# A change to a kernel

A Trainium2 kernel in raw Bass. Each change is traced through the code before it is run; then its result is given, and at the end why.

## The inputs

From the reference program:

~~~python
D_MODEL = 1024
BATCH = 1
SEQ = 512
DEPTH = 2
GRID_W = 64
CTX_LEN = 256
N_MIXERS = 2
EXPAND = 2
D_BRANCH = EXPAND * D_MODEL
FNET_GROUPS = 8
FNET_GROUP_DIM = D_BRANCH // FNET_GROUPS
RET_QK_DIM = 256
RET_HEADS = D_MODEL // RET_QK_DIM
RET_V_DIM = D_BRANCH // RET_HEADS
RET_CHUNK = 128
RET_IN_DIM = 2 * RET_HEADS * RET_QK_DIM + 2 * D_BRANCH
ROPE_BASE = 10000.0
EPS = 1e-6
N_FNET_LAYERS = (DEPTH + 1) // 2
N_RET_LAYERS = DEPTH // 2
kernel_name = 'hybrid_fnet_retention_dit_trunk'
_drawn_inputs = setup_inputs
def setup_inputs(seed: int = 0) -> dict:
    key = jax.random.key(seed)
    ks = jax.random.split(key, 16)
    f32 = jnp.float32
    nrm = lambda k, s: jax.random.normal(k, s, f32)
    return {
        'x': nrm(ks[0], (BATCH, SEQ, D_MODEL)),
        'c': nrm(ks[1], (BATCH, D_MODEL)),
        'ctx': nrm(ks[2], (BATCH, CTX_LEN, D_MODEL)),
        'c_ctx': nrm(ks[3], (D_MODEL,)),
        'norm_g': 1.0 + 0.02 * nrm(ks[4], (DEPTH, D_MODEL)),
        'ada_w': nrm(ks[5], (DEPTH, D_MODEL, 3 * D_MODEL)) * (0.5 * D_MODEL ** -0.5),
        'ada_b': 0.01 * nrm(ks[6], (DEPTH, 3 * D_MODEL)),
        'fnet_w_in': nrm(ks[7], (N_FNET_LAYERS, D_MODEL, 2 * D_BRANCH)) * D_MODEL ** -0.5,
        'fnet_w_out': nrm(ks[8], (N_FNET_LAYERS, D_BRANCH, D_MODEL)) * D_BRANCH ** -0.5,
        'ret_w_in': nrm(ks[9], (N_RET_LAYERS, D_MODEL, RET_IN_DIM)) * D_MODEL ** -0.5,
        'ret_w_out': nrm(ks[10], (N_RET_LAYERS, D_BRANCH, D_MODEL)) * D_BRANCH ** -0.5,
        'ret_decay': (-5.0 - jnp.arange(RET_HEADS, dtype=f32))[None, None, :]
                     + 0.1 * nrm(ks[11], (N_RET_LAYERS, 2, RET_HEADS)),
        'final_g': 1.0 + 0.02 * nrm(ks[12], (D_MODEL,)),
    }
def setup_inputs(seed=0):
    import zlib
    import numpy as np
    out = dict(_drawn_inputs(seed))
    spreads = {}
    factors = {'norm_g': 6.865, 'ada_b': 4.977, 'final_g': 2.888}
    for name, (base, spread) in spreads.items():
        noise = np.random.default_rng([zlib.crc32(name.encode()), seed]).standard_normal(out[name].shape)
        drawn = base * np.exp(spread * noise) if base else spread * noise
        out[name] = __import__('jax').numpy.asarray(drawn.astype(out[name].dtype))
    for name, factor in factors.items():
        out[name] = (out[name] * factor).astype(out[name].dtype)
    return out
~~~

## The kernel

This version passes the check below. Parts that the changes do not touch are left out, as marked.

~~~python
from contextlib import ExitStack
import numpy as np
import concourse.bass as bass
from concourse import mybir
F32 = mybir.dt.float32
F32R = mybir.dt.float32r
I32 = mybir.dt.int32
ALU = mybir.AluOpType
ACT = mybir.ActivationFunctionType
P = 128
D = 1024
KT = D // P
LAT, CTX = 512, 256
TOK = LAT + CTX
TT = TOK // P
DB = 2048
FT = DB // P
GROUPS, GDIM = 8, 256
HEADS, QK, DV = 4, 256, 512
# ... lines 20 to 30 left out
SLOT_Z = SLOT_U + 2 * (GROUPS - 1)
Z_PER = 6
SLOT_OUT0 = SLOT_Z + Z_PER * GROUPS
SLOT_HEAD = SLOT_OUT0 + 2 * KT
HEAD_PER = 12
SLOT_OUT1 = SLOT_HEAD + HEAD_PER * HEADS
SLOTS = SLOT_OUT1 + 2 * KT
RAW_BUFS = 3
CHUNKS = 4 + GROUPS
V_BANK = (0, 2, 3, 4, 5, 1)
POOL_TILES = 3
DONE0 = 4
SPLIT0 = 6
PHASES = {
# ... lines 45 to 51 left out
def raw_at(phase, n):
    _, bufs, first, before = PHASES[phase]
# ... lines 54 to 83 left out
def build(nc, x_lat, x_ctx, x_rows, small_in, decay_in, stream, tables_in, rope_in, out):
    ctx = ExitStack()
    with ctx:
        def sb(name, shape, dt=F32):
            return ctx.enter_context(nc.sbuf_tensor(name, shape, dt))
        def sem(name):
            return ctx.enter_context(nc.semaphore(name))
# ... lines 91 to 95 left out
        xreg = sb("xreg", [P, 2 * KT * NF])
        gate = sb("gate", [P, FT * TOK])
        raw = sb("raw", [P, RAW_BUFS, SLOT])
        small = sb("small", [P, 88])
        csf = sb("csf", [P, 2 * KT])
        mod_t = sb("mod_t", [P, 4 * CHUNKS, 4])
        mod0 = sb("mod0", [P, 16, 2])
# ... lines 103 to 108 stand in the diff
        dki = sb("dki", [P, 8], I32)
        dist = sb("dist", [P, 512 + NF])
        banks = ctx.enter_context(nc.psum_tensor("banks", [P, 8 * 512], F32))
        def bank(b, n=512, off=0, parts=P):
            return banks[0:parts, 512 * b + off:512 * b + off + n]
# ... lines 114 to 117 left out
        h_hi = hreg[:, 0:KT * TOK].rearrange("p (k t) -> p k t", k=KT)
        h_lo = hreg[:, KT * TOK:2 * KT * TOK].rearrange("p (k t) -> p k t", k=KT)
        xl, xc = xreg[:, 0:KT * LAT], xreg[:, KT * LAT:KT * TOK]
        TAIL = 8192
        sq_t = gate[:, TAIL:TAIL + 2 * TOK].rearrange("p (b n) -> p b n", b=2)
        cos_t = gate[:, TAIL + 1536:TAIL + 2048]
# ... lines 124 to 129 stand in the diff
        x3 = xl.rearrange("p (k t) -> p k t", k=KT)
        xc3 = xc.rearrange("p (k t) -> p k t", k=KT)
        x_tok = gate[:, 0:TT * D].rearrange("p (t n) -> p t n", t=TT)
        xs = [hreg[:, TT * D * i:TT * D * (i + 1)].rearrange("p (t n) -> p t n", t=TT)
              for i in range(2)]
        xf = gate[:, TT * D:2 * TT * D].rearrange("p (k n) -> p k n", k=KT)
# ... lines 136 to 142 stand in the diff
        tables = [wreg[:, TABLE_COLS * i:TABLE_COLS * (i + 1)] for i in range(2)]
        at = [0]
        def take(a, b):
            v = wreg[:, at[0]:at[0] + a * b].rearrange("p (a b) -> p a b", a=a)
# ... lines 147 to 160 left out
        tok_ss, tok_rstd = dist[:, TOK:TOK + TT], dist[:, TOK + 8:TOK + 8 + TT]
        shift0 = dist[:, TOK + 16:TOK + 32].rearrange("p (k v) -> p k v", v=2)
        q_f = gate[:, TT * D + P + 2 * TOK:TT * D + P + 2 * TOK + NF]
        def g0(kk, part):
# ... lines 165 to 171 left out
        def g1(kk, part):
# ... lines 173 to 188 left out
        g_final = small[:, 32:40]
# ... lines 190 to 193 left out
        s_x = [sem(f"x_tokens_in{i}") for i in range(TT)]
        s_raw = [sem(f"raw_in{i}") for i in range(RAW_BUFS)]
        s_xt, s_rope, s_out = sem("x_columns_in"), sem("rope_in"), sem("out_stored")
        s_xl2, s_xc2 = sem("xl_again"), sem("xc_again")
        s_row = sem("nyq_row_in")
        ones_set, ident4_set, ident_set = sem("ones_set"), sem("ident4_set"), sem("ident_set")
        eps_set = sem("eps_set")
        hi_done, split_done, slot_done = sem("hi_done"), sem("split_done"), sem("slot_done")
# ... lines 202 to 205 left out
        tok_sq, tok_root, tok_rstd_done = sem("tok_sq_done"), sem("tok_root_done"), sem("tok_rstd")
# ... lines 207 to 211 left out
        hf_hi, hf_lo = sem("h_transform_hi"), sem("h_transform_lo")
# ... lines 213 to 215 left out
        u_done, q_copied, ds_done = sem("u_done"), sem("q_copied"), sem("ds_done")
        nyq_mm, nyq_vec = sem("nyq_mm"), sem("nyq_vec")
        z_done, gated = sem("z_done"), sem("gated")
        ghi, glo = sem("g_hi_done"), sem("g_lo_done")
# ... lines 220 to 225 stand in the diff
        step, rest_done, ln_done = sem("vector_step"), sem("rest_done"), sem("ln_done")
        turned, summed = sem("turned"), sem("turn_summed")
        qkhi, qklo = sem("qk_hi_done"), sem("qk_lo_done")
        z1_done, vhi, vlo = sem("z1_done"), sem("v_hi_done"), sem("v_lo_done")
# ... lines 230 to 237 left out
        gained, out_vec, out_pool = sem("gained"), sem("out_vec"), sem("out_pool")
        block = ctx.enter_context(nc.Block())
        @block.sync
        def _(sp):
            def load(phase, n, t):
                bufs = PHASES[phase][1]
                buf = raw_at(phase, n)[0]
                sp.wait_ge(split_done, 2 * t + (2 - 2 * bufs + SPLIT0))
                sp.dma_start(raw[:, buf, :], stream[t]).then_inc(s_raw[buf], 16)
            sp.dma_start(small[:, :], small_in).then_inc(s_small, 16)
            sp.dma_start(dk[:, 0, :], decay_in.partition_broadcast(P)).then_inc(s_decay, 16)
            sp.dma_start(xreg[:, 0:FEAT_COLS], tables_in[:, 0:FEAT_COLS]).then_inc(s_feat, 16)
            for t in range(2):
                load("start", t, t)
            for t in range(TT):
# ... lines 253 to 255 left out
                sp.dma_start(x_tok[:, t, :], x_rows[t]).then_inc(s_x[t], 16)
# ... lines 257 to 264 left out
            with sp.Fori(0, KT) as j:
                for n in range(2):
                    load("out0", n, 2 * j + (SLOT_OUT0 + n))
            with sp.Fori(0, HEADS) as h:
                for n in range(HEAD_PER):
                    load("head", n, HEAD_PER * h + (SLOT_HEAD + n))
# ... lines 271 to 285 stand in the diff
            def link(instruction):
                steps[0] += 1
                instruction.then_inc(pool_step, 1)
                pool.wait_ge(pool_step, steps[0])
            def decay_first():
                d = [dk[:, i, :] for i in range(10)]
                tt = lambda o, a, b, op: link(pool.tensor_tensor(o, a, b, op))
# ... lines 293 to 309 left out
                pool.tensor_scalar(d[7], d[3], -1.0, 1.0, ALU.mult, ALU.add).then_inc(rest_done, 1)
# ... lines 311 to 329 left out
            pool.memset(ones[:, :], 1.0).then_inc(ones_set, 1)
            pool.memset(ident4[:, :], 0.0).then_inc(ident4_set, 1)
            pool.wait_ge(ident4_set, 1)
            pool.affine_select(out=ident4[:, :], in_=ident4[:, :], compare_op=ALU.not_equal,
                               fill=1.0, base=0, pattern=[[-1, 4]],
# ... lines 335 to 341 left out
            pool.wait_ge(xs_lo, TT)
            pool.dma_start(tmp_t[:, :, 0:LAT],
                           x_lat.rearrange("p (k t) -> p k t", k=KT)).then_inc(s_xt, 16)
            pool.dma_start(tmp_t[:, :, LAT:TOK],
                           x_ctx.rearrange("p (k t) -> p k t", k=KT)).then_inc(s_xt, 16)
            def nyquist_weights(g):
                pool.wait_ge(wf_lo, KT * g + KT)
                for part in range(2):
# ... lines 350 to 359 stand in the diff
            pool.wait_ge(rstd_row, 1)
            for k in range(KT):
                pool.tensor_tensor(tmp_t[:, k, :], tmp_t[:, k, :], rstd0, ALU.mult).then_inc(x_normed, 1)
                pool.wait_ge(x_normed, k + 1)
                for v, (a, b) in enumerate(((0, LAT), (LAT, TOK))):
                    pool.tensor_scalar(tmp_t[:, k, a:b], tmp_t[:, k, a:b], amul[:, 0, k, v:v + 1],
                                       mod0[:, k, v:v + 1], ALU.mult, ALU.add).then_inc(h_made, 1)
# ... lines 367 to 397 left out
            pool.wait_ge(glo, FT)
            pool.dma_start(gate[:, TAIL + 1536:TAIL + 2560], rope_in).then_inc(s_rope, 16)
            pool.wait_ge(rstd_done, 1)
# ... lines 401 to 404 left out
            pool.wait_ge(rstd_done, 2)
# ... lines 406 to 409 left out
            def norm_head(h):
                for i in range(1, 4):
# ... lines 412 to 414 left out
                    pool.tensor_tensor(head_rstd, head_rstd, p_f[:, i % 2, :],
                                       ALU.add).then_inc(oacc, 1)
# ... lines 417 to 421 left out
            def head(h, first):
                if not first:
                    norm_head(h - 1)
                def sums(n):
# ... lines 426 to 428 left out
                    pool.tensor_tensor(turn[2], turn[2], turn[3], ALU.add).then_inc(summed, 1)
                sums(0)
                if not first:
                    gate_head(h - 1)
                sums(1)
            head(0, True)
            with pool.Fori(1, HEADS) as h:
# ... lines 436 to 446 stand in the diff
                buf, landed = raw_at(phase, n)
                act.wait_ge(s_raw[buf], raw_step(phase, per) * i + landed if per else landed)
                for a in range(2):
                    c = slice(a * SLOT // 2, (a + 1) * SLOT // 2)
                    act.wait_ge(slot_done, 2 * t + (a + 1 - 4 + DONE0))
                    act.activation(ring[:, n % 2, 0, c], raw[:, buf, c], ACT.Copy).then_inc(hi_done, 1)
            def wf_hi_tiles(g, s):
                for r in range(4 * s, 4 * s + 4):
                    act.wait_ge(wf_mm, KT * g + r + 1)
                    act.activation(wf[0][:, r, :], bank(4 + r % 4, WCOLS), ACT.Copy).then_inc(wf_hi, 1)
            act.wait_ge(s_small, 16)
            act.activation(csf[:, :], small[:, 0:16], ACT.Silu).then_inc(csf_done, 1)
            act.wait_ge(s_feat, 16)
            act.activation(tables[0][:, 0:FEAT_COLS], xreg[:, 0:FEAT_COLS],
                           ACT.Copy).then_inc(tab_hi, 1)
            hi("start", 0, 0)
            hi("start", 1, 1)
            def x_root(t):
# ... lines 465 to 470 left out
                act.activation(tok_rstd[:, t:t + 1], tok_ss[:, t:t + 1], ACT.Sqrt, scale=1.0 / D,
                               bias=eps[:, :]).then_inc(tok_root, 1)
# ... lines 473 to 477 left out
            for t in range(2, TT):
                x_root(t)
                if t > 3:
                    act.wait_ge(tok_rstd_done, t)
                    act.activation(xs[0][:, t - 1, :], x_tok[:, t - 1, :], ACT.Copy,
                                   scale=tok_rstd[:, t - 1:t]).then_inc(xs_hi_act, 1)
            hi("start", 2, 2)
            hi("start", 3, 3)
            for k in range(KT):
                act.wait_ge(dft_done, k + 1)
                b = bank(2 * (k % 2) + 1)
                for dst, src, n in ((NF, 0, HALF - 2), (HALF, LAT // 2, CHALF),
                                    (NF + HALF - 2, LAT // 2 + CHALF, CHALF - 2)):
                    act.activation(xf[:, k, dst:dst + n], b[:, src:src + n],
                                   ACT.Copy).then_inc(sine_out, 1)
# ... lines 493 to 500 left out
            for k in range(KT):
                for v, kind, a, src, n in TRANSFORM_PARTS:
                    act.activation(hf[0][kind][:, k, a:a + n], xf[:, k, src:src + n], ACT.Copy,
                                   scale=amul[:, 0, k, v:v + 1]).then_inc(hf_hi, 1)
# ... lines 505 to 520 left out
            act.activation(rstd0, banks[:, 2 * 512:2 * 512 + TOK], ACT.Copy).then_inc(rstd_row, 1)
# ... lines 522 to 526 left out
            for k in range(KT):
                act.wait_ge(h_made, 2 * k + 2)
                act.activation(h_hi[:, k, :], tmp_t[:, k, :], ACT.Copy).then_inc(hhi_done, 1)
            def g_hi(kk):
                act.wait_ge(gated, 8 * (kk // 2) + 8)
                act.activation(g0(kk, 0), gate0[:, kk, :], ACT.Copy).then_inc(ghi, 1)
            def gates(jj, q, split=None, last=False):
# ... lines 534 to 544 left out
                if split is not None:
                    act.wait_ge(gated, 8 * split + 8)
                    for half in range(2):
                        act.activation(g0_hi_at(2 * split + half), one(gate0, 2 * split + half),
                                       ACT.Copy).then_inc(ghi, 1)
# ... lines 550 to 557 left out
                g_hi(kk)
            hi("out0", 2, SLOT_OUT0 + 2)
            hi("out0", 3, SLOT_OUT0 + 3)
            g_hi(14)
# ... lines 562 to 569 stand in the diff
                    act.activation(one(tmp_t[:, :, a:b], m), one(x, m), ACT.Copy,
                                   scale=one(amul[:, 1, :, v:v + 1], m)).then_inc(scaled, 1)
            act.wait_ge(mods, 2)
            act.wait_ge(glo, FT)
            x1_tile(0, 0)
            x1_tile(1, 1)
            with act.Fori(1, 3) as jj:
                for q in range(2):
                    hi("out0", 4 + 2 * q + 2 - 4, 4 * jj + (SLOT_OUT0 + 2 * q + 2), jj, 4)
                    hi("out0", 4 + 2 * q + 3 - 4, 4 * jj + (SLOT_OUT0 + 2 * q + 3), jj, 4)
                    x1_tile(2 * jj + q, q)
            hi("out0", 14, SLOT_OUT0 + 14)
# ... lines 582 to 594 stand in the diff
                else:
# ... lines 596 to 605 stand in the diff
                for i in range(4):
                    act.wait_ge(pv_done, 6 * h + 6)
                    if i == 3:
                        act.wait_ge(oacc, 3 * h + 1)
                    dst = head_rstd if i == 0 else p_f[:, i % 2, :]
                    act.activation(dst, bank(2 + i), ACT.Square).then_inc(osq, 1)
            def o_root(h):
                act.wait_ge(oss, h + 1)
                act.activation(head_rstd, bank(6), ACT.Sqrt, scale=1.0 / DV,
                               bias=eps[:, :]).then_inc(oroot, 1)
            def g1_hi(kk):
# ... lines 617 to 620 left out
                act.activation(g1(kk, 0), gate1[:, kk, :], ACT.Copy).then_inc(ghi, 1)
            def head(h, first=False, last=False):
                def used(s):
# ... lines 624 to 627 left out
                def turned_hi(n, dst):
                    for i in range(2):
                        act.wait_ge(summed, 4 * h + 2 * n + i + 1)
                        act.activation(dst[:, i, 0:LAT], turn[2 * i],
                                       ACT.Copy).then_inc(qkhi, 1)
# ... lines 633 to 645 left out
                act.activation(k_s[0][:, 0, LAT:TOK], bank(3, CTX), ACT.Copy).then_inc(qkhi, 1)
                act.activation(k_s[0][:, 1, LAT:TOK], bank(5, CTX), ACT.Copy).then_inc(qkhi, 1)
# ... lines 648 to 659 left out
                for t in range(TT):
                    act.activation(v_s[0][:, t, :], bank(V_BANK[t]), ACT.Copy).then_inc(vhi, 1)
                if last:
                    act.wait_ge(ogated, 12)
                for t in range(TT):
# ... lines 665 to 670 left out
                    act.activation(p_s[0][:, t % 2, :], p_f[:, t % 2, :],
                                   ACT.Copy).then_inc(phi, 1)
# ... lines 673 to 681 left out
            act.activation(dk[:, 1, 0:1], eps[:, :], ACT.Sqrt).then_inc(warm, 1)
# ... lines 683 to 692 left out
            def x2_sq(m, q):
                act.wait_ge(x1_done, m + (2 * KT + 1 + 4))
                act.wait_ge(acc_done, m + (2 * KT + 4))
                act.activation(sq_t[:, q, 0:LAT], one(x3, m), ACT.Square).then_inc(sq_done, 1)
            x2_sq(0, 0)
            x2_sq(1, 1)
            with act.Fori(1, 3) as jj:
                for q in range(2):
                    hi("out1", 2 * q + 2, 4 * jj + (SLOT_OUT1 + 2 * q + 2), jj, 4)
                    hi("out1", 2 * q + 3, 4 * jj + (SLOT_OUT1 + 2 * q + 3), jj, 4)
                    x2_sq(2 * jj + q, q)
            hi("out1", 14, SLOT_OUT1 + 14)
            hi("out1", 15, SLOT_OUT1 + 15)
            x2_sq(6, 0)
            for m in range(POOL_TILES):
# ... lines 708 to 717 stand in the diff
            def link(instruction):
                steps[0] += 1
                instruction.then_inc(step, 1)
                dve.wait_ge(step, steps[0])
            def lo(phase, n, t):
                buf = raw_at(phase, n)[0]
                for a in range(2):
                    c = slice(a * SLOT // 2, (a + 1) * SLOT // 2)
                    dve.wait_ge(hi_done, 2 * t + (a + 1))
                    dve.tensor_tensor(ring[:, n % 2, 1, c], raw[:, buf, c],
                                      f32(ring[:, n % 2, 0, c]), ALU.subtract).then_inc(split_done, 1)
# ... lines 729 to 737 left out
            def copy_rows(c, used):
                dve.wait_ge(slot_done, 2 * used + (2 + DONE0))
                dve.wait_ge(rows_tr, c + 1)
                dve.tensor_copy(rows, bank(7, parts=4)).then_inc(rows_done, 1)
# ... lines 742 to 751 left out
            def multiplier(layer, scale):
                g = g_norm[layer].unsqueeze(2).to_broadcast([P, KT, 2])
                link(dve.tensor_scalar(scale, scale, 1.0, 0.0, ALU.add, ALU.add))
                dve.tensor_tensor(amul[:, layer, :, :], scale, g, ALU.mult).then_inc(mods, 1)
# ... lines 756 to 758 left out
            dve.sem_inc(x1_done, 4)
            dve.sem_inc(acc_done, 3)
            dve.memset(eps[:, :], EPS).then_inc(eps_set, 1)
# ... lines 762 to 830 left out
            for k in range(KT):
                for v, kind, a, src, size in TRANSFORM_PARTS:
                    n += 1
                    dve.wait_ge(hf_hi, n)
                    dve.scalar_tensor_tensor(out=hf[1][kind][:, k, a:a + size],
# ... lines 836 to 838 left out
                                             op1=ALU.subtract).then_inc(hf_lo, 1)
# ... lines 840 to 846 left out
            def u_group(g, n, phase):
                sum_diff(g)
                wf_lo_tiles(g + 1, 0)
                lo(phase, n, 2 * g + (SLOT_U + 2))
# ... lines 851 to 858 stand in the diff
                u_group(g, 0, "u")
            u_group(GROUPS - 2, 0, "z")
            sum_diff(GROUPS - 1)
            dve.wait_ge(nyq_mm, 1)
            dve.tensor_copy(nyq_p, bank(2, NF, parts=GROUPS)).then_inc(nyq_vec, 1)
# ... lines 864 to 867 left out
            def gates(jj, q, split=None, first=False, last=False):
# ... lines 869 to 878 left out
                if split is not None:
                    for half in range(2):
                        kk = 2 * split + half
                        dve.wait_ge(ghi, kk + 1)
                        dve.tensor_tensor(g0_lo_at(kk), one(gate0, kk), f32(g0_hi_at(kk)),
                                          ALU.subtract).then_inc(glo, 1)
# ... lines 885 to 891 left out
            def g_lo(kk):
                dve.wait_ge(ghi, kk + 1)
                dve.tensor_tensor(g0(kk, 1), gate0[:, kk, :], f32(g0(kk, 0)),
                                  ALU.subtract).then_inc(glo, 1)
# ... lines 896 to 902 left out
            multiplier(1, mod1[:, 2 * KT:3 * KT, :])
            g_lo(14)
            g_lo(15)
            lo("out0", 4, SLOT_OUT0 + 4)
            lo("out0", 5, SLOT_OUT0 + 5)
            dve.wait_ge(glo, FT)
# ... lines 909 to 922 stand in the diff
                                      ALU.add).then_inc(acc_done, 1)
            for m in range(2):
                x1_tile(m, (bank(m), bank(2, CTX, CTX * m)), SLOT_OUT0 + 3)
            for m in range(2):
                x1_squares(m, m)
            with dve.Fori(1, 3) as jj:
                for q in range(2):
                    lo("out0", 2 * q + 2, 4 * jj + (SLOT_OUT0 + 2 * q + 2))
                    lo("out0", 2 * q + 3, 4 * jj + (SLOT_OUT0 + 2 * q + 3))
# ... lines 932 to 953 stand in the diff
                dve.scalar_tensor_tensor(out=h_lo[:, k, a:b], in0=tmp_t[:, k, a:b],
                                         scalar=mod1[:, 8 + k, v:v + 1], in1=f32(h_hi[:, k, a:b]),
                                         op0=ALU.add, op1=ALU.subtract).then_inc(hlo_done, 1)
# ... lines 957 to 965 stand in the diff
                h1_low(k, 1, LAT, TOK)
            def o_rstd(h):
                dve.wait_ge(oroot, h + 1)
                dve.reciprocal(head_rstd, head_rstd).then_inc(orstd, 1)
            def o_norm(h, first, end):
# ... lines 971 to 976 left out
            def last_norm():
                dve.wait_ge(orstd, HEADS)
                for i in range(4):
                    if i == 2:
                        dve.wait_ge(ogated, FT - 3)
# ... lines 982 to 985 left out
                    if i % 2:
                        dve.wait_ge(onorm, FT - 3 + i)
                        dve.tensor_tensor(gate1[:, FT - 4 + i, :], gate1[:, FT - 4 + i, :],
                                          p_f[:, 1, :], ALU.mult).then_inc(vec_gated, 1)
            def g1_lo(kk):
                dve.wait_ge(ghi, FT + kk + 1)
                dve.tensor_tensor(g1(kk, 1), gate1[:, kk, :], f32(g1(kk, 0)),
                                  ALU.subtract).then_inc(glo, 1)
            def head(h, first=False, last=False):
                lf, nlb = dk[:, 9, bass.ds(h, 1)], dk[:, 8, bass.ds(h + 4, 1)]
                def used(s):
# ... lines 997 to 1000 left out
                def turns(n, a, b):
                    for dst, src, w in ((0, a, cos_t), (1, b, sin_t), (2, a, sin_t), (3, b, cos_t)):
                        dve.tensor_tensor(turn[dst], bank(src), w, ALU.mult).then_inc(turned, 1)
                def part_lo(n, dst, src):
                    dve.wait_ge(qkhi, 6 * h + n)
                    dve.tensor_tensor(dst[1], src, f32(dst[0]), ALU.subtract).then_inc(qklo, 1)
# ... lines 1007 to 1095 left out
            dve.wait_ge(ogated, FT - 2)
            dve.wait_ge(vec_gated, 2)
            dve.memset(acc_t[:, 0:LAT], 0.0).then_inc(acc_done, 1)
            def x2_tile(m, b, used):
                dve.wait_ge(slot_done, 2 * used + (2 + DONE0))
                dve.scalar_tensor_tensor(out=one(x3, m), in0=bank(b),
                                         scalar=one(mod1[:, :, 0:1], m + 24), in1=one(x3, m),
                                         op0=ALU.mult, op1=ALU.add).then_inc(x1_done, 1)
            def x2_squares(m, q):
                dve.wait_ge(sq_done, m + (2 * KT + 1))
                dve.wait_ge(acc_done, m + (2 * KT + 5))
                dve.tensor_tensor(acc_t[:, 0:LAT], acc_t[:, 0:LAT], sq_t[:, q, 0:LAT],
                                  ALU.add).then_inc(acc_done, 1)
            for m in range(2):
                x2_tile(m, m, SLOT_OUT1 + 3)
            for m in range(2):
                x2_squares(m, m)
            with dve.Fori(1, 3) as jj:
                for q in range(2):
                    lo("out1", 2 * q + 2, 4 * jj + (SLOT_OUT1 + 2 * q + 2))
# ... lines 1116 to 1134 stand in the diff
                pe.matmul(out, left[0], right[0], start=start, stop=False)
                pe.matmul(out, left[0], right[1], start=False, stop=False)
                return pe.matmul(out, left[1], right[0], start=False, stop=stop)
            def split(t, half):
                pe.wait_ge(split_done, 2 * t + (half + 1 + SPLIT0))
            def part_of(par, col, n=P):
                return tuple(ring[:, par, part, col:col + n] for part in range(2))
            def h_part(k, a, b):
                return h_hi[:, k, a:b], h_lo[:, k, a:b]
            def project(par, t, chunks):
                for half in range(2):
# ... lines 1146 to 1149 left out
                    last.then_inc(slot_done, 1)
            def group_ends(shared, i, tile):
                return (not shared or i == 0 or tile == 0), (not shared or i == 0 or tile == 1)
            def project_pair(t, chunks, ready=None, between=None, shared=False, middle=None):
                for k in range(KT):
# ... lines 1155 to 1165 left out
                    if k % 2:
                        last.then_inc(slot_done, 1)
                    if k == KT // 2 and between is not None:
                        between()
            def both_chunks(lat, ctx_out):
                return (0, LAT, lat), (LAT, TOK, ctx_out)
            def transform_weights(g, t):
                for r in range(KT):
# ... lines 1174 to 1182 left out
                    if r % 4 == 3:
                        pe.sem_inc(slot_done, 2)
# ... lines 1185 to 1287 left out
            def out_pair(t, chunks, g, ready, between=None, shared=False):
                for kk in range(FT):
                    if kk % 2 == 0:
                        split(t + kk // 4, kk // 2 % 2)
                    pe.wait_ge(glo, ready + kk + 1)
# ... lines 1293 to 1298 left out
                    if kk % 2:
                        last.then_inc(slot_done, 1)
                    if kk == 3 and between is not None:
                        between()
            def out_tile(t, chunks, g):
                for kk in range(FT):
                    if kk % 4 == 0:
                        split(t + kk // 8, kk // 4 % 2)
                    for a, b, o in chunks:
                        last = mm3(o, part_of(kk // 8, P * (kk % 8)),
                                   (g(kk, 0)[:, a:b], g(kk, 1)[:, a:b]), kk == 0, kk == FT - 1)
                    if kk % 4 == 3:
                        last.then_inc(slot_done, 1)
            pe.wait_ge(z_done, 4 * GROUPS + 4)
            out_pair(SLOT_OUT0, [both_chunks(bank(i), bank(2, CTX, CTX * i)) for i in range(2)],
                     g0, 0, between=lambda: turn_rows(CHUNKS - 1), shared=True)
            pe.wait_ge(z_done, 4 * GROUPS + 8)
# ... lines 1316 to 1334 stand in the diff
                    project(s % 2, at(s), ((0, LAT, bank(b)),))
# ... lines 1336 to 1343 stand in the diff
                    pe.wait_ge(pf_done, 6 * h)
                    lat_pair(0, 0, 1, between=lambda: o_sum(h - 1))
                    pe.wait_ge(oroot, h)
                lat_pair(2, 7, 6)
                if first:
# ... lines 1349 to 1357 left out
                for s in range(7, 11):
                    for i in range(2):
# ... lines 1360 to 1364 left out
                        last.then_inc(slot_done, 1)
# ... lines 1366 to 1394 left out
            with pe.Fori(1, HEADS) as h:
                head(h)
            pe.wait_ge(vlo, 6 * HEADS)
            pe.wait_ge(z1_done, 4 * HEADS)
            pe.wait_ge(pf_done, 6 * HEADS)
            out_pair(SLOT_OUT1, [((0, LAT, bank(i)),) for i in range(2)], g1, FT,
                     between=lambda: o_sum(HEADS - 1))
# ... lines 1402 to 1413 stand in the diff
    return w[2 * P * k:2 * P * (k + 1), first:first + 512].reshape(2, P, 512).transpose(
        1, 0, 2).reshape(P, SLOT)
def pairs(w, rows, cols):
# ... lines 1417 to 1419 left out
def weight_stream(ada_w, fnet_in, fnet_out, ret_in, ret_out):
# ... lines 1421 to 1427 left out
    def ada(c):
        layer, first = c // 6, 512 * (c % 6)
# ... lines 1430 to 1490 left out
~~~

## The check

Each version is built for the chip and then run in the instruction-level simulator with its race detector on. The run must end, and the outputs must be finite and agree with the reference within bounds. A version can fail by a data race, a semaphore race, a deadlock, NaN or inf, wrong values, a read of memory that it has not written, or a refusal by the build. The simulator fills memory that was never written with NaN and refuses most reads of bytes that still belong to an earlier tile.

## Change 1, to the kernel above

~~~diff
--- before.py
+++ after.py
@@ -103,6 +103,7 @@
         mod1 = sb("mod1", [P, 32, 2])
         amul = sb("amul", [P, 2, KT, 2])
         ones = sb("ones", [P, P])
+        ident = sb("ident", [P, P])
         ident4 = sb("ident4", [4, 4])
         eps = sb("eps", [P, 1])
         dk = sb("dk", [P, 10, 8])
@@ -124,6 +125,8 @@
         sin_t = gate[:, TAIL + 2048:TAIL + 2560]
         acc_t = gate[:, TAIL + 2560:TAIL + 2560 + TOK]
         rstd_t = gate[:, TAIL + 3328:TAIL + 3328 + TOK]
+        spread = gate[:, 6144:6144 + TOK].rearrange("p (t n) -> p t n", t=TT)
+        tok_rms = small[:, 0:TT]
         tmp_t = gate[:, 0:KT * TOK].rearrange("p (k t) -> p k t", k=KT)
         gate0 = gate[:, :].rearrange("p (f t) -> p f t", f=FT)
         gate1 = gate[:, 0:FT * LAT].rearrange("p (f t) -> p f t", f=FT)
@@ -136,7 +139,6 @@
         squares = gate[:, TT * D:TT * D + 2 * D].rearrange("p (b n) -> p b n", b=2)
         hf = [[hreg[:, (2 * part + kind) * KT * NF:(2 * part + kind + 1) * KT * NF].rearrange(
             "p (k n) -> p k n", k=KT) for kind in range(2)] for part in range(2)]
-        ident = gate[:, TT * D:TT * D + P]
         diag = gate[:, TT * D + P:TT * D + P + TOK].rearrange("p (t n) -> p t n", t=TT)
         rstd0 = gate[:, TT * D + P + TOK:TT * D + P + 2 * TOK]
         y3 = xreg[:, :].rearrange("p (g n) -> p g n", g=GROUPS)
@@ -220,6 +222,9 @@
         x1_done, sq_done, acc_done = sem("x1_done"), sem("sq_done"), sem("acc_done")
         scaled, sum_sq_done = sem("x_scaled"), sem("sum_sq_done")
         root_done, rstd_done = sem("root_done"), sem("rstd_done")
+        spread_done, rows_spread = sem("spread_done"), sem("rows_spread")
+        last_lat, last_half = sem("last_tile_lat"), sem("last_tile_half")
+        x2_half, sq_half, acc_half = sem("x2_half"), sem("sq_half"), sem("acc_half")
         t_vec, t_pool = sem("t_vec"), sem("t_pool")
         vec_gated = sem("o_gated_by_vector")
         warm, pool_step = sem("root_table_loaded"), sem("gpsimd_step")
@@ -271,15 +276,13 @@
             with sp.Fori(0, KT) as j:
                 for n in range(2):
                     load("out1", n, 2 * j + (SLOT_OUT1 + n))
-            for m in range(KT):
-                if m < POOL_TILES:
-                    sp.wait_ge(out_pool, m + 1)
-                    src = tmp_t[:, m, 0:LAT]
-                else:
-                    sp.wait_ge(out_vec, m - POOL_TILES + 1)
-                    src = x3[:, m, :]
-                sp.dma_start(out[m], src).then_inc(s_out, 16)
-            sp.wait_ge(s_out, 16 * KT)
+            for h in range(2):
+                c = slice(LAT // 2 * h, LAT // 2 * (h + 1))
+                for a, b in ((POOL_TILES, 6), (6, KT)):
+                    sp.wait_ge(out_vec, (KT - POOL_TILES) * h + b - POOL_TILES)
+                    sp.dma_start(out[a:b].rearrange("m p t -> p m t")[:, :, c],
+                                 x3[:, a:b, c]).then_inc(s_out, 16)
+            sp.wait_ge(s_out, 16 * 6)
         @block.gpsimd
         def _(pool):
             steps = [0]
@@ -350,10 +353,9 @@
                     pool.tensor_copy(nyq_w[part][:, :, g:g + 1],
                                      f32(wf[part][:, :, GDIM:GDIM + 1])).then_inc(nyq_copied, 1)
             nyquist_weights(0)
-            pool.wait_ge(hf_lo, KT + 1)
-            pool.memset(ident, 0.0).then_inc(ident_set, 1)
+            pool.memset(ident[:, :], 0.0).then_inc(ident_set, 1)
             pool.wait_ge(ident_set, 1)
-            pool.affine_select(out=ident, in_=ident, compare_op=ALU.not_equal, fill=1.0, base=0,
+            pool.affine_select(out=ident[:, :], in_=ident[:, :], compare_op=ALU.not_equal, fill=1.0, base=0,
                                pattern=[[-1, P]], channel_multiplier=1).then_inc(ident_set, 1)
             decay_second()
             pool.wait_ge(s_xt, 32)
@@ -436,11 +438,13 @@
                 head(h, False)
             norm_head(HEADS - 1)
             gate_head(HEADS - 1, (0, 2))
-            pool.wait_ge(rstd_done, 3)
-            for m in range(POOL_TILES):
-                pool.wait_ge(gained, m + 1)
-                pool.tensor_tensor(tmp_t[:, m, 0:LAT], tmp_t[:, m, 0:LAT], rstd_t[:, 0:LAT],
-                                   ALU.mult).then_inc(out_pool, 1)
+            for h in range(2):
+                c = slice(LAT // 2 * h, LAT // 2 * (h + 1))
+                pool.wait_ge(rstd_done, 3 + h)
+                for m in range(POOL_TILES):
+                    pool.wait_ge(gained, m + 1)
+                    pool.tensor_tensor(tmp_t[:, m, c], tmp_t[:, m, c], rstd_t[:, c],
+                                       ALU.mult).then_inc(out_pool, 1)
         @block.scalar
         def _(act):
             def hi(phase, n, t, i=0, per=0):
@@ -562,8 +566,16 @@
             g_hi(15)
             hi("out0", 4, SLOT_OUT0 + 4)
             hi("out0", 5, SLOT_OUT0 + 5)
-            def x1_tile(m, q):
-                for v, (a, b, x) in enumerate(((0, LAT, x3), (LAT, TOK, xc3))):
+            def root(n, first, tiles):
+                act.wait_ge(sum_sq_done, n + 1)
+                act.activation(tok_rms[:, first:first + tiles], bank(4, tiles, first), ACT.Sqrt,
+                               scale=1.0 / D, bias=eps[:, :]).then_inc(root_done, 1)
+            def rstd_copy(n, a, b, src):
+                act.wait_ge(rows_spread, n + 1)
+                act.activation(rstd_t[:, a:b], src, ACT.Copy).then_inc(rstd_done, 1)
+            def x1_tile(m, q, parts=(0, 1)):
+                for v in parts:
+                    a, b, x = ((0, LAT, x3), (LAT, TOK, xc3))[v]
                     act.wait_ge(x1_done, 2 * m + (v + 1 + 4))
                     act.wait_ge(acc_done, 2 * m + (v + 1))
                     act.activation(sq_t[:, q, a:b], one(x, m), ACT.Square).then_inc(sq_done, 1)
@@ -582,13 +594,11 @@
             hi("out0", 15, SLOT_OUT0 + 15)
             x1_tile(6, 0)
             act.activation(dk[:, 1, 0:1], eps[:, :], ACT.Sqrt).then_inc(warm, 1)
+            x1_tile(7, 1, (0,))
+            root(0, 0, 4)
+            x1_tile(7, 1, (1,))
             hi("head", 0, SLOT_HEAD)
             hi("head", 1, SLOT_HEAD + 1)
-            x1_tile(7, 1)
-            def root(n, a, b):
-                act.wait_ge(sum_sq_done, n + 1)
-                act.activation(rstd_t[:, a:b], banks[:, a:b], ACT.Sqrt, scale=1.0 / D,
-                               bias=eps[:, :]).then_inc(root_done, 1)
             def h1_hi(k, v, a, b):
                 if v == 0 and k not in (2, 5):
                     act.wait_ge(t_vec, [0, 1, 3, 4, 6, 7].index(k) + 1)
@@ -596,10 +606,12 @@
                     act.wait_ge(t_pool, (2, 5).index(k) + 1 if v == 0 else k + 3)
                 act.activation(h_hi[:, k, a:b], tmp_t[:, k, a:b], ACT.Identity,
                                bias=mod1[:, 8 + k, v:v + 1]).then_inc(hhi_done, 1)
-            root(0, 0, LAT)
-            root(1, LAT, TOK)
+            rstd_copy(0, 0, LAT, bank(2))
             for k in range(KT):
                 h1_hi(k, 0, 0, LAT)
+                if k == 4:
+                    root(1, 4, 2)
+            rstd_copy(1, LAT, TOK, bank(3, CTX))
             for k in range(KT):
                 h1_hi(k, 1, LAT, TOK)
             def o_squares(h):
@@ -708,10 +720,21 @@
                 act.activation(tmp_t[:, m, 0:LAT], x3[:, m, :], ACT.Copy,
                                scale=g_final[:, m:m + 1]).then_inc(gained, 1)
             act.activation(dk[:, 1, 0:1], eps[:, :], ACT.Sqrt).then_inc(warm, 1)
-            x2_sq(7, 1)
-            act.wait_ge(sum_sq_done, 3)
-            act.activation(rstd_t[:, 0:LAT], bank(0), ACT.Sqrt, scale=1.0 / D,
-                           bias=eps[:, :]).then_inc(root_done, 1)
+            act.wait_ge(acc_done, 7 + (2 * KT + 4))
+            for h in range(2):
+                c = slice(LAT // 2 * h, LAT // 2 * (h + 1))
+                act.wait_ge(x2_half, h + 1)
+                act.activation(sq_t[:, 1, c], x3[:, KT - 1, c], ACT.Square).then_inc(sq_half, 1)
+                act.wait_ge(sum_sq_done, 3 + h)
+                act.activation(tok_rms[:, 2 * h:2 * h + 2], bank(0, 2, 2 * h), ACT.Sqrt, scale=1.0 / D,
+                               bias=eps[:, :]).then_inc(root_done, 1)
+                act.wait_ge(rows_spread, 3 + h)
+                act.activation(rstd_t[:, c], bank(1 + h, LAT // 2), ACT.Copy).then_inc(rstd_done, 1)
+            for h in range(2):
+                c = slice(LAT // 2 * h, LAT // 2 * (h + 1))
+                act.wait_ge(out_pool, POOL_TILES * (h + 1))
+                act.dma_start(out[0:POOL_TILES].rearrange("m p t -> p m t")[:, :, c],
+                              tmp_t[:, 0:POOL_TILES, c]).then_inc(s_out, 16)
         @block.vector
         def _(dve):
             steps = [0]
@@ -851,8 +874,9 @@
                 wf_lo_tiles(g + 1, 1)
                 lo(phase, n + 1, 2 * g + (SLOT_U + 3))
             dve.wait_ge(ident_set, 2)
+            dve.wait_ge(hf_lo, 12)
             for t in range(TT):
-                dve.tensor_scalar(diag[:, t, :], ident, tok_rstd[:, t:t + 1], None,
+                dve.tensor_scalar(diag[:, t, :], ident[:, :], tok_rstd[:, t:t + 1], None,
                                   ALU.mult).then_inc(diag_done, 1)
             u_group(0, 0, "u")
             with dve.Fori(1, GROUPS - 2) as g:
@@ -909,14 +933,17 @@
             dve.memset(acc_t, 0.0).then_inc(acc_done, 1)
             dve.wait_ge(s_xl2, 16)
             dve.wait_ge(s_xc2, 16)
-            def x1_tile(m, banks_lc, used):
-                dve.wait_ge(slot_done, 2 * used + (2 + DONE0))
-                for v, x in enumerate((x3, xc3)):
+            def x1_tile(m, banks_lc, used, parts=(0, 1)):
+                if used is not None:
+                    dve.wait_ge(slot_done, 2 * used + (2 + DONE0))
+                for v in parts:
+                    x = (x3, xc3)[v]
                     dve.scalar_tensor_tensor(out=one(x, m), in0=banks_lc[v],
                                              scalar=one(mod1[:, :, v:v + 1], m), in1=one(x, m),
                                              op0=ALU.mult, op1=ALU.add).then_inc(x1_done, 1)
-            def x1_squares(m, q):
-                for v, (a, b) in enumerate(((0, LAT), (LAT, TOK))):
+            def x1_squares(m, q, parts=(0, 1)):
+                for v in parts:
+                    a, b = ((0, LAT), (LAT, TOK))[v]
                     dve.wait_ge(sq_done, 2 * m + (v + 1))
                     dve.wait_ge(acc_done, 2 * m + (v + 3))
                     dve.tensor_tensor(acc_t[:, a:b], acc_t[:, a:b], sq_t[:, q, a:b],
@@ -932,22 +959,34 @@
                     x1_tile(2 * jj + q, (bank(3 + 2 * q), bank(4 + 2 * q, CTX)),
                             4 * jj + (SLOT_OUT0 + 2 * q + 1))
                     x1_squares(2 * jj + q, q)
-            for q in range(2):
-                if q == 0:
-                    lo("out0", 14, SLOT_OUT0 + 14)
-                    lo("out0", 15, SLOT_OUT0 + 15)
-                else:
-                    lo("head", 0, SLOT_HEAD)
-                x1_tile(6 + q, (bank(3 + 2 * q), bank(4 + 2 * q, CTX)), SLOT_OUT0 + 13 + 2 * q)
-                x1_squares(6 + q, q)
+            lo("out0", 14, SLOT_OUT0 + 14)
+            lo("out0", 15, SLOT_OUT0 + 15)
+            x1_tile(6, (bank(3), bank(4, CTX)), SLOT_OUT0 + 13)
+            x1_squares(6, 0)
+            def token_rstd(n, first, tiles):
+                dve.wait_ge(root_done, n + 1)
+                r = tok_rms[:, first:first + tiles]
+                link(dve.reciprocal(r, r))
+                dve.tensor_tensor(spread[:, first:first + tiles, :],
+                                  ident[:, :].unsqueeze(1).to_broadcast([P, tiles, P]),
+                                  r.unsqueeze(2).to_broadcast([P, tiles, P]),
+                                  ALU.mult).then_inc(spread_done, 1)
+            last_banks = bank(5), bank(6, CTX)
+            dve.wait_ge(last_lat, 1)
+            x1_tile(7, last_banks, None, (0,))
+            x1_squares(7, 1, (0,))
+            dve.wait_ge(glo, FT)
+            dve.wait_ge(ident_set, 2)
+            token_rstd(0, 0, 4)
+            x1_tile(7, last_banks, SLOT_OUT0 + 15, (1,))
+            x1_squares(7, 1, (1,))
+            lo("head", 0, SLOT_HEAD)
             lo("head", 1, SLOT_HEAD + 1)
-            dve.wait_ge(root_done, 1)
-            dve.reciprocal(rstd_t[:, 0:LAT], rstd_t[:, 0:LAT]).then_inc(rstd_done, 1)
-            dve.wait_ge(rstd_done, 1)
+            dve.wait_ge(rows_spread, 1)
             def h1_norm(k):
                 if k < KT and k not in (2, 5):
                     dve.wait_ge(scaled, 2 * k + 1)
-                    dve.tensor_tensor(tmp_t[:, k, 0:LAT], tmp_t[:, k, 0:LAT], rstd_t[:, 0:LAT],
+                    dve.tensor_tensor(tmp_t[:, k, 0:LAT], tmp_t[:, k, 0:LAT], bank(2),
                                       ALU.mult).then_inc(t_vec, 1)
             def h1_low(k, v, a, b):
                 dve.wait_ge(hhi_done, KT * (v + 1) + k + 1)
@@ -957,9 +996,8 @@
             h1_norm(0)
             h1_norm(1)
             for k in range(KT):
-                if k == 1:
-                    dve.wait_ge(root_done, 2)
-                    dve.reciprocal(rstd_t[:, LAT:TOK], rstd_t[:, LAT:TOK]).then_inc(rstd_done, 1)
+                if k == 5:
+                    token_rstd(1, 4, 2)
                 h1_norm(k + 2)
                 h1_low(k, 0, 0, LAT)
             for k in range(KT):
@@ -1116,19 +1154,33 @@
                     lo("out1", 2 * q + 3, 4 * jj + (SLOT_OUT1 + 2 * q + 3))
                     x2_tile(2 * jj + q, 7 - q, 4 * jj + (SLOT_OUT1 + 2 * q + 1))
                     x2_squares(2 * jj + q, q)
-            for q in range(2):
-                if q == 0:
-                    lo("out1", 14, SLOT_OUT1 + 14)
-                    lo("out1", 15, SLOT_OUT1 + 15)
-                x2_tile(6 + q, 7 - q, SLOT_OUT1 + 13 + 2 * q)
-                x2_squares(6 + q, q)
-            dve.wait_ge(root_done, 3)
-            dve.reciprocal(rstd_t[:, 0:LAT], rstd_t[:, 0:LAT]).then_inc(rstd_done, 1)
-            dve.wait_ge(rstd_done, 3)
-            for m in range(POOL_TILES, KT):
-                dve.scalar_tensor_tensor(out=x3[:, m, :], in0=x3[:, m, :], scalar=g_final[:, m:m + 1],
-                                         in1=rstd_t[:, 0:LAT], op0=ALU.mult,
-                                         op1=ALU.mult).then_inc(out_vec, 1)
+            lo("out1", 14, SLOT_OUT1 + 14)
+            lo("out1", 15, SLOT_OUT1 + 15)
+            x2_tile(6, 7, SLOT_OUT1 + 13)
+            x2_squares(6, 0)
+            def last_out(h):
+                c = slice(LAT // 2 * h, LAT // 2 * (h + 1))
+                dve.wait_ge(rows_spread, 3 + h)
+                for m in range(POOL_TILES, KT):
+                    dve.scalar_tensor_tensor(out=x3[:, m, c], in0=x3[:, m, c],
+                                             scalar=g_final[:, m:m + 1], in1=bank(1 + h, LAT // 2),
+                                             op0=ALU.mult, op1=ALU.mult).then_inc(out_vec, 1)
+            for h in range(2):
+                c = slice(LAT // 2 * h, LAT // 2 * (h + 1))
+                if h == 0:
+                    dve.wait_ge(last_half, 1)
+                else:
+                    dve.wait_ge(slot_done, 2 * SLOTS + DONE0)
+                dve.scalar_tensor_tensor(out=x3[:, KT - 1, c], in0=bank((6, 4)[h], LAT // 2),
+                                         scalar=mod1[:, 24 + KT - 1, 0:1], in1=x3[:, KT - 1, c],
+                                         op0=ALU.mult, op1=ALU.add).then_inc(x2_half, 1)
+                dve.wait_ge(sq_half, h + 1)
+                dve.wait_ge(acc_done, KT - 1 + (2 * KT + 5))
+                dve.tensor_tensor(acc_t[:, c], acc_t[:, c], sq_t[:, 1, c], ALU.add).then_inc(acc_half, 1)
+                if h == 0:
+                    dve.wait_ge(glo, 2 * FT)
+                token_rstd(2 + h, 2 * h, 2)
+                last_out(h)
         @block.tensor
         def _(pe):
             def mm3(out, left, right, start, stop):
@@ -1316,19 +1368,51 @@
             pe.wait_ge(mod_copied, CHUNKS + 1)
             for q in range(2):
                 out_tile(SLOT_OUT0 + 4 + 2 * q, both_chunks(bank(3 + 2 * q), bank(4 + 2 * q, CTX)), g0)
-            with pe.Fori(2, 4) as jj:
+            with pe.Fori(2, 3) as jj:
                 for q in range(2):
                     pe.wait_ge(x1_done, 4 * jj + (2 * q + 2))
                     out_tile(4 * jj + (SLOT_OUT0 + 2 * q),
                              both_chunks(bank(3 + 2 * q), bank(4 + 2 * q, CTX)), g0)
-            pe.wait_ge(acc_done, 2 * KT + 3)
-            pe.matmul(bank(0), ones[:, :], acc_t[:, 0:LAT], start=True, stop=True).then_inc(sum_sq_done, 1)
-            pe.wait_ge(acc_done, 2 * KT + 4)
-            pe.matmul(bank(1, CTX), ones[:, :], acc_t[:, LAT:TOK], start=True,
-                      stop=True).then_inc(sum_sq_done, 1)
+            pe.wait_ge(x1_done, 14)
+            out_tile(SLOT_OUT0 + 12, both_chunks(bank(3), bank(4, CTX)), g0)
+            pe.wait_ge(x1_done, 16)
+            def out_last(t, chunks, g, arrived, between):
+                for n, (a, b, o) in enumerate(chunks):
+                    for kk in range(FT):
+                        if n == 0 and kk % 4 == 0:
+                            split(t + kk // 8, kk // 4 % 2)
+                        last = mm3(o, part_of(kk // 8, P * (kk % 8)), (g(kk, 0)[:, a:b], g(kk, 1)[:, a:b]),
+                                   kk == 0, kk == FT - 1)
+                        if n == 1 and kk % 4 == 3:
+                            last.then_inc(slot_done, 1)
+                        if n == 1:
+                            between(kk)
+                    if n == 0:
+                        last.then_inc(arrived, 1)
+            def token_sums(first, tiles, out):
+                for t in range(first, first + tiles):
+                    last = pe.matmul(out[:, t:t + 1], acc_t[:, P * t:P * t + P], ones[:, 0:1],
+                                     start=True, stop=True)
+                last.then_inc(sum_sq_done, 1)
+            def token_rows(n, first, tiles, out):
+                pe.wait_ge(spread_done, n + 1)
+                for t in range(tiles):
+                    last = pe.matmul(out[:, P * t:P * t + P], ones[:, :], spread[:, first + t, :],
+                                     start=True, stop=True)
+                last.then_inc(rows_spread, 1)
+            def lat_sums(kk):
+                if kk == 9:
+                    pe.wait_ge(acc_done, 2 * KT + 3)
+                    pe.wait_ge(x1_done, 18)
+                    token_sums(0, 4, bank(4))
+            out_last(SLOT_OUT0 + 14, both_chunks(bank(5), bank(6, CTX)), g0, last_lat, lat_sums)
+            token_rows(0, 0, 4, bank(2))
             def o_sum(h):
                 pe.wait_ge(oacc, 3 * h + 3)
                 pe.matmul(bank(6), ones[:, :], head_rstd, start=True, stop=True).then_inc(oss, 1)
+            def ctx_sums():
+                pe.wait_ge(acc_done, 2 * KT + 4)
+                token_sums(4, 2, bank(4))
             def head(h, first=False):
                 at = lambda s: HEAD_PER * h + (SLOT_HEAD + s)
                 def lat(s, b):
@@ -1336,8 +1420,8 @@
                 def lat_pair(s, b0, b1, ready=None, between=None):
                     project_pair(at(s), [((0, LAT, bank(b0)),), ((0, LAT, bank(b1)),)], ready, between)
                 if first:
-                    pe.wait_ge(root_done, 2)
-                    lat_pair(0, 0, 1, KT)
+                    lat_pair(0, 0, 1, KT, between=ctx_sums)
+                    token_rows(1, 4, 2, bank(3))
                 else:
                     pe.wait_ge(vlo, 6 * h)
                     pe.wait_ge(z1_done, 4 * h)
@@ -1402,12 +1486,24 @@
             pe.wait_ge(oroot, HEADS)
             for q in range(2):
                 out_tile(SLOT_OUT1 + 4 + 2 * q, ((0, LAT, bank(7 - q)),), g1)
-            with pe.Fori(2, 4) as jj:
+            with pe.Fori(2, 3) as jj:
                 for q in range(2):
                     pe.wait_ge(x1_done, 2 * jj + (q + 2 * KT + 3))
                     out_tile(4 * jj + (SLOT_OUT1 + 2 * q), ((0, LAT, bank(7 - q)),), g1)
-            pe.wait_ge(acc_done, 3 * KT + 5)
-            pe.matmul(bank(0), ones[:, :], acc_t[:, 0:LAT], start=True, stop=True).then_inc(sum_sq_done, 1)
+            pe.wait_ge(x1_done, 2 * 3 + (2 * KT + 3))
+            out_tile(SLOT_OUT1 + 12, ((0, LAT, bank(7)),), g1)
+            pe.wait_ge(x1_done, 2 * 3 + (1 + 2 * KT + 3))
+            def half_sums(kk):
+                if kk == 8:
+                    pe.wait_ge(acc_half, 1)
+                    token_sums(0, 2, bank(0))
+                if kk == 14:
+                    token_rows(2, 0, 2, bank(1))
+            out_last(SLOT_OUT1 + 14, ((0, LAT // 2, bank(6, LAT // 2)),
+                                      (LAT // 2, LAT, bank(4, LAT // 2))), g1, last_half, half_sums)
+            pe.wait_ge(acc_half, 2)
+            token_sums(2, 2, bank(0))
+            token_rows(3, 2, 2, bank(2))
 def mtile(w, cols):
     return w[:, cols].reshape(KT, P, P).transpose(1, 0, 2).reshape(P, SLOT)
 def wide(w, first, k):
~~~

### Trace

1. The hunks in diff order:
 - `ident` becomes its own [P,P] tensor. `spread` is gate columns 6144:6912 and `tok_rms` is small[:,0:6].
 - Seven new semaphores are added.
 - SP stores the x3 tiles by halves, and ACT stores the pool tiles.
 - Pool loses its `hf_lo` wait before the `ident` memset and does its last multiply by halves.
 - ACT gains `root` and `rstd_copy`, with new placing of `x1_tile(7)` and a halved tail.
 - DVE gains the `hf_lo` 12 wait, `token_rstd`, a split tile 7, bank(2) as `in1`, and a halved tail.
 - PE peels its last tiles into `out_last` and adds `token_sums` and `token_rows` over banks 0 to 4.

2. `ident` removal: does anything now overwrite live xf data? Pool's wait protected gate 6144:6272, which is no longer written. `diag` still covers 6272:7040, where xf starts at 6144 with TT * D / KT = 768 columns per k. So `diag` touches k=0 and k=1. `hf_lo` 12 at four parts per k covers k=0..2, more than the old 9. Pool writes `ident`, increments `ident_set` to 2, and DVE waits for 2.

3. `spread` overlay: 6144 is where tmp_t ends (8*768), and 6912 is below TAIL. In layer 0 it holds gate0 tile 8; DVE waits `glo` FT first, and every `glo` follows its `ghi`. In layer 1 it lies on gate1 tiles 12 and 13, and `glo` 2*FT comes before `token_rstd(2...)`. The old contents of small[:,0:6] are read by the Silu at the start on ACT, and ACT waits for `tok_sq` of its own later activations before `root` writes there; `g_final` is at 32:40.

4. Layer 0 counters. x1_done is 4+2m after m tiles. PE waits 14 for m=6 (banks 3, 4, read by m=4) and 16 for m=7 (banks 5, 6, read by m=5). acc_done is 3+1 plus one per add, so 19 is m=7's latent add and 20 its context add. ACT's `x1_tile(7,1,(0,))` waits x1_done 19 and acc_done 15; the add waits sq_done 15 and acc_done 17. These agree.

5. Does `out_last` deadlock at kk==9 of n=1? PE waits acc_done 19 and x1_done 18. DVE needs `last_lat` 1, incremented at the end of n=0. n=0 needs slots 14 and 15 split; `hi` for 15 needs slot 13 done, which `out_tile(SLOT_OUT0+12)` gives. DVE runs both `lo` calls before tile 6. No wait there needs n=1. The four `slot_done` increments come in n=1 at kk 3, 7, 11, 15, after both chunks' use of each part. Split waits in n=0 cover n=1. The cycle does not exist.

6. Sums: `token_sums(0,4,bank(4))` writes columns 0..3. Bank 4 was read by tile 6's context part, so x1_done 18 closes it. lhsT is acc_t [128,128] and rhs ones [128,1], giving token sums by partition. The open accumulation is in bank 6, so `start=True` in bank 4 clears no live bits. ACT's Sqrt reads `bank(4,4,0)` after sum_sq_done 1. DVE's reciprocal goes through `link`, then ident times r makes diagonals; ones times a diagonal gives each row r[token]. `token_rows(0)` fills all of bank 2.

7. The h1 phase. DVE `lo("head",1)` needs slot OUT0+15 done; PE can finish since acc_done 19 came earlier. `h1_low(4)` precedes `token_rstd(1)` at k==5. PE's `between` runs after k==4, giving sum_sq_done 2; ACT's `root(1)` follows `h1_hi(4)`. So hlo for k=4, ctx sum, root, DVE k=5 is a chain with no return edge. `token_rows(1,4,2,bank(3))` follows pair k=7, needing h1_low(7), which does not need bank(3). ACT copies bank 3 after all v=0 tiles, then rstd_done 2 frees Pool's context work.

8. Could ctx_sums overwrite bank 4 under root(0)? PE already waited `spread_done` 1, which follows root_done 1. Bank 3 in the head's context projection needs the context h tiles, which follow rstd_done 2. Bank 0/1 lost the `root_done` 2 wait, but their last readers are tiles 0 and 1, below the x1_done waits of step 4.

9. Bank 2 is read by ACT's `rstd_copy(0...)` and by DVE's `h1_norm` after the same rows_spread 1, with nothing ordering the two. Is this a fault? No byte is written, so it is no data race on bytes. The Trainium skill's PSUM page does say that two engines reading one bank and quadrant together collide on the chip. The same shape recurs at banks 1 and 2 in the tail (`last_out` beside the ACT copy). Whether the simulator's detector flags two reads is not shown; this stays a possible B.

10. Final tail. x1_done enters at 20 with one per tile; PE waits 25 and 26, freeing banks 7 and 6. Bank 4 for the second half was last read in head normalisation, before `glo` 2*FT. x2_sq's old rule gives acc_done 27 for buffer 1, and ACT waits 7+20=27. DVE waits 7+21=28, tile 6's add. mod1 index 24+7=31 is in range.

11. PE kk==8 waits acc_half 1: DVE had `last_half` from n=0 and sq_half 1 from ACT. kk==14 waits spread_done 3: DVE needs root_done 3, from sum_sq_done 3 at kk==8. Then `last_out(0)` and ACT's copy pass on rows_spread 3. For h=1, DVE waits slot_done 2*SLOTS+4, the old tile-7 value, reached at kk 15. The second sums go to bank 0 columns 2, 3, after ACT's first read via spread_done 3. Rows go to bank 2, read as `bank(1+h)` at h=1.

12. In-place write of x3[:,7,c] in `last_out` follows ACT's Square by sq_half. The second add touches acc_t 256:512, disjoint from PE's first-half read.

13. Stores: out_vec thresholds are 3, 5, 8, 10, matching five tiles per half. out_pool 3 and 6 match Pool. Pool waits rstd_done 3 and 4, the ACT copies. Six DMAs give s_out 96, the full total, so sharing it is safe. Shapes match [P,tiles,256].

14. Operands: each DVE instruction has at most one PSUM tensor; Pool touches only SBUF; DMAs leave from SBUF. The growth is 512 bytes of SBUF per partition.

15. No certain fault was found. The riskiest new access is PE's mid-tile `token_sums` into bank 4, closed by `pe.wait_ge(x1_done, 18)` with acc_done 19. The unordered paired reads of one bank in step 9 are the residual doubt. The forecast is a pass.

Verdict before the run: it passes the check (chance of passing: 77 in 100).

### Result

The version failed with a data race.

~~~text
PsumBankConflict: PSUM bank conflict (core 0): DVE READ(banks) and the earlier Activation READ(banks) both use PSUM bank 2, partitions 0-31, and nothing orders them: the earlier instruction is Activation instruction #433 and engine DVE is only synchronized with Activation instructions through #432.
Prior Instruction I-1997 : ACT Activation wait:S[rows_spread]>=1 out=[dt.float32@gate_set+11520:[[12288, 128], [1, 512]]] in=[dt.float32@banks_set+1024:[[4096, 128], [1, 512]], 0, 1, 0] func=ActivationFunctionType.Copy  update:S[rstd_done]++1
Current Instruction I-3848 : DVE TensorTensor wait:S[x_scaled]>=1 out=[dt.float32@gate_set:[[12288, 128], [1, 512]]] in=[dt.float32@gate_set:[[12288, 128], [1, 512]], dt.float32@banks_set+1024:[[4096, 128], [1, 512]]] op=AluOpType.mult  update:S[t_vec]++1
~~~

## Trying a fix

Step 9 found this pairing. Activation #433 is `rstd_copy(0, ...)` and the DVE TensorTensor is `h1_norm`, both on bank 2. DVE must wait for the copy's `rstd_done`, which follows `rows_spread`. `last_out` needs the same at both halves, for banks 1 and 2.

~~~diff
--- before.py
+++ after.py
@@ -983,5 +983,5 @@
             lo("head", 0, SLOT_HEAD)
             lo("head", 1, SLOT_HEAD + 1)
-            dve.wait_ge(rows_spread, 1)
+            dve.wait_ge(rstd_done, 1)
             def h1_norm(k):
                 if k < KT and k not in (2, 5):
@@ -1161,5 +1161,5 @@
             def last_out(h):
                 c = slice(LAT // 2 * h, LAT // 2 * (h + 1))
-                dve.wait_ge(rows_spread, 3 + h)
+                dve.wait_ge(rstd_done, 3 + h)
                 for m in range(POOL_TILES, KT):
                     dve.scalar_tensor_tensor(out=x3[:, m, c], in0=x3[:, m, c],
~~~

ACT's four copies are now the only increments of `rstd_done`, so counts 1, 3 and 4 name exactly the copies that read bank 2, bank 1 and bank 2. Each copy waited for the matching `rows_spread`, so PE's rows stay ordered before DVE. No copy waits for the DVE reads behind it, so no cycle arises. The remaining risk is another bank or byte conflict later in the run that this first stop hid. Chance of passing: 84 in 100.

The patched version passed the check.

The run confirms the added order: DVE's reads now follow ACT's copy, which removes the unordered pair itself. The patched version was not run on a chip. The overlap of copy and reads that it gives up is what the bank rule forbids. "DVE must wait" is too strong: rows written to a separate bank for each reader could also serve. In layer 0 the opposite order, with ACT's copy waiting for all of DVE's reads of bank 2, would close a cycle: `h1_norm(3)` comes after `h1_low(0, ...)`, which waits for a `hhi_done` that ACT gives only after the copy. The two changed waits were not tested apart, so the need for the `last_out` one is not proven.

## Why change 1 failed

The checker asks for an order between two engines on one bank and quadrant, reads included, and the Trainium skill's PSUM page agrees. Before the change DVE took `rstd_t` from SBUF and only ACT read the token sums from PSUM. On a chip the failing version risks `PSUM_COLLISION`, mostly with wrong data. Actual overlap of this pair was not run.

The trace in hindsight. Step 9 found the exact pair and then left it as a doubt: "Whether the simulator's detector flags two reads is not shown". It reasoned "No byte is written, so it is no data race on bytes". The check's text does not mention PSUM banks, but the result reports the bank conflict as a data race, and the PSUM page cited in that step includes reads against reads. The printed lines showed a broken rule of that page, so a failure should have been given far more weight. Step 15 then treated a missing order, present on every schedule, as "residual doubt". Its "No certain fault was found" is false, and it was wrong to call the `token_sums` write into bank 4 the riskiest access, since its own waits close that one.

Step 9's second case, `last_out` beside the ACT copy on banks 1 and 2, has the same printed shape; the failing run reported only the first pair. The patched version orders both cases.

Step 2 took four parts per k as fact, though `TRANSFORM_PARTS` is left out. Its claim that `hf_lo` 12 covers k=0..2 was therefore not established from the printed lines.

To carry over. When a change makes ACT and DVE both read a matmul result straight from PSUM, check that the two reads of one bank and quadrant are ordered with each other. A shared wait on the PE producer does not order them. The same holds for any two of PE, ACT and DVE on one bank and quadrant, whether they read or write.
